# A change to a kernel

A Trainium2 kernel in Tile. Each change is traced through the code before it is run; then its result is given, and at the end why.

## The inputs

From the reference program:

~~~python
D_MODEL = 1024
BATCH = 1
SEQ = 1024
DEPTH = 1
PLE_DIM = 256
CONV_HEADS = 8
CONV_HEAD_DIM = 64
CONV_WIDTH = CONV_HEADS * CONV_HEAD_DIM
CONV_K = 3
MLA_HEADS = 8
Q_LORA = 256
KV_LORA = 128
QK_NOPE = 64
QK_ROPE = 32
V_HEAD = 64
MLA_WIDTH = MLA_HEADS * V_HEAD
D_MIX = CONV_WIDTH + MLA_WIDTH
D_IN = 3 * CONV_WIDTH + Q_LORA + KV_LORA + QK_ROPE
D_FF = 2816
FFN_CONV_K = 3
Q_BLOCK = 128
ROPE_THETA = 10000.0
EPS = 1e-6
kernel_name = "hybrid_shortconv_mla_convffn_ple"
_first_inputs = setup_inputs
_narrow_inputs = setup_inputs
~~~

The reference program's inputs, by name, type and shape:

~~~text
x: float32 [1, 1024, 1024]
p: float32 [1, 1, 1024, 256]
norm_mix_g: float32 [1, 1024]
w_in: float32 [1, 1024, 1952]
conv_w: float32 [1, 3, 512]
q_norm_g: float32 [1, 256]
w_uq: float32 [1, 256, 768]
kv_norm_g: float32 [1, 128]
w_ukv: float32 [1, 128, 1024]
w_o: float32 [1, 1024, 1024]
norm_ffn_g: float32 [1, 1024]
w_up: float32 [1, 1024, 5632]
ffn_conv_w: float32 [1, 3, 5632]
ffn_conv_b: float32 [1, 5632]
w_down: float32 [1, 2816, 1024]
ple_norm_g: float32 [1, 1024]
w_ple_gate: float32 [1, 1024, 1024]
w_ple_proj: float32 [1, 256, 1024]
final_norm_g: float32 [1024]
~~~

## The kernel

This version passes the check below.

~~~python
from contextlib import ExitStack
import concourse.bass as bass
import concourse.tile as tile
from concourse import mybir
from concourse._compat import with_exitstack
F32 = mybir.dt.float32
FR = mybir.dt.float32r
I32 = mybir.dt.int32
AF = mybir.ActivationFunctionType
ALU = mybir.AluOpType
AX = mybir.AxisListType
P = 128
S = 1024
D = 1024
H = 8
NC_ = D // P
NFF = 22
EPS = 1e-6
SCALE = 96.0 ** -0.5
GROUPS = [4, 4, 4, 4, 3, 3]
V_MIX, V_FFN, V_PLE, V_FIN, V_Q, V_KV, V_CW, V_FW, V_FB = 0, 8, 16, 24, 32, 34, 35, 47, 179
NV = 223
U_CONV, U_OC, U_OM, U_UP, U_GATE, U_PROJ = 0, 12, 16, 20, 64, 72
@with_exitstack
def tile_block(ctx, tc, xT, pT, wlat, wun, wdn, wuq, wukv, vecs, cst, out):
    nc = tc.nc
    mm = nc.tensor.matmul
    act = nc.scalar.activation
    tt = nc.vector.tensor_tensor
    ptt = nc.gpsimd.tensor_tensor
    stt = nc.vector.scalar_tensor_tensor
    ctx.enter_context(tc.manual_schedule(engines={mybir.EngineType.PE}))
    def pool(name, side, bufs=1):
        st = ExitStack()
        p = st.enter_context(tc.tile_pool(name=name, bufs=bufs, side=side, reuse_waits="tile"))
        return p, st.close
    const, const_done = pool("const", "left")
    wp, wp_done = pool("wp", "left", 2)
    tmp, tmp_done = pool("tmp", "left", 4)
    ps = ctx.enter_context(tc.tile_pool(name="ps", bufs=2, space=bass.MemoryType.PSUM))
    dram = ctx.enter_context(tc.tile_pool(name="dram", bufs=1, space=bass.MemoryType.DRAM))
    f = lambda t: t.bitcast(F32)
    HALF = [slice(0, 512), slice(512, 1024)]
    tpool = [tmp]
    def ft(dt=F32, shape=None):
        return tpool[0].tile(shape or [P, S], dt, name="tmp")
    def big():
        return ps.tile([P, S], F32, name="big")
    def small():
        return ps.tile([P, 512], F32, name="small", bufs=4)
    def halves(p):
        return [p[:, s] for s in HALF]
    def pieces(acc):
        if isinstance(acc, list):
            return [(acc[i], HALF[i]) for i in range(2)]
        return [(acc, slice(0, S))]
    clock = [0.0]
    later = []
    def defer(us, fn):
        later.append((clock[0] + us, len(later), fn))
    def tick(us):
        clock[0] += us
        while True:
            due = [x for x in later if x[0] <= clock[0]]
            if not due:
                return
            x = min(due)
            later.remove(x)
            x[2]()
    def flush():
        while later:
            x = min(later)
            later.remove(x)
            x[2]()
    vec = const.tile([P, NV], F32, name="vec")
    nc.scalar.dma_start(out=vec, in_=vecs)
    ident = const.tile([P, P], F32, name="ident")
    ones = const.tile([P, 1], F32, name="ones")
    nc.vector.memset(ones, 1.0)
    eps = const.tile([P, 1], F32, name="eps")
    nc.vector.memset(eps, EPS)
    onesr = const.tile([P, P], FR, name="onesr")
    nc.vector.memset(f(onesr), 1.0)
    def vc(i):
        return vec[:, i:i + 1]
    def load_raw(src, n=1024, eng=None):
        raw = wp.tile([P, n], F32, name="wraw", bufs=3)
        (eng or nc.sync).dma_start(out=raw, in_=src)
        return raw
    def load_unit(src, n=1024):
        raw = load_raw(src, n)
        wh = wp.tile([P, n], FR, name="whi")
        wl = wp.tile([P, n], FR, name="wlo")
        act(out=wh, in_=raw, func=AF.Copy)
        ptt(out=wl, in0=raw, in1=f(wh), op=ALU.subtract)
        return wh, wl
    def gemm(acc, wh, wl, xh, xl, first, last, sl=HALF):
        hv = acc if isinstance(acc, list) else halves(acc)
        for p, s in zip(hv, sl):
            mm(p, wh, xh[:, s], start=first, stop=False)
        for p, s in zip(hv, sl):
            mm(p, wh, xl[:, s], start=False, stop=False)
        for p, s in zip(hv, sl):
            mm(p, wl, xh[:, s], start=False, stop=last)
        tick(0.00127 * sum(x.stop - x.start for x in sl))
    def blocks(acc, w, base, xh, xl, ks, n):
        for k in ks:
            c = slice((base + k) * P, (base + k) * P + P)
            gemm(acc, w[0][:, c], w[1][:, c], xh[k], xl[k], k == 0, k == n - 1)
    def unit_gemm(u, xh, xl, acc=None):
        w = load_unit(wun[u])
        acc = acc or big()
        blocks(acc, w, 0, xh, xl, range(8), 8)
        return acc
    def rsqrt(y, v, t, square):
        ts = nc.vector.tensor_scalar
        yi = y.bitcast(I32)
        ts(out=yi, in0=v.bitcast(I32), scalar1=1, scalar2=None, op0=ALU.logical_shift_right)
        ts(out=yi, in0=yi, scalar1=-1.0, scalar2=float(0x5F3759DF), op0=ALU.mult, op1=ALU.add)
        for _ in range(3):
            if square is None:
                stt(out=t, in0=y, scalar=-0.5, in1=y, op0=ALU.mult, op1=ALU.mult)
                tt(out=t, in0=t, in1=v, op=ALU.mult)
            else:
                square(out=t, in_=y, func=AF.Square)
                stt(out=t, in0=t, scalar=-0.5, in1=v, op0=ALU.mult, op1=ALU.mult)
            stt(out=y, in0=t, scalar=1.5, in1=y, op0=ALU.add, op1=ALU.mult)
    def rbc(ss, dim, r, wait, then, gap=0.5):
        n = ss.shape[1]
        sh = ft(FR)[:, 0:n]
        sl = ft(FR)[:, 0:n]
        nc.vector.tensor_copy(out=sh, in_=ss)
        tt(out=sl, in0=ss, in1=f(sh), op=ALU.subtract)
        q = ft()[:, 0:n]
        parts = [slice(c, min(c + 512, n)) for c in range(0, n, 512)]
        def part(i):
            s = parts[i]
            p = small()[:, 0:s.stop - s.start]
            mm(p, onesr, sh[:, s], start=True, stop=False)
            mm(p, onesr, sl[:, s], start=False, stop=True)
            act(out=ss[:, s], in_=p, func=AF.Identity, scale=1.0 / dim, bias=eps)
            rsqrt(r[:, s], ss[:, s], q[:, s], act)
            if i + 1 < len(parts):
                defer(gap, lambda: part(i + 1))
            else:
                then(r)
        defer(wait, lambda: part(0))
    def rbc_last(ss, dim, then):
        n = ss.shape[1] // P
        p8 = small()
        for t in range(n):
            mm(p8[:, t:t + 1], ss[:, t * P:t * P + P], ones, start=True, stop=True)
        v, y, t = [const.tile([P, n], F32, name=m) for m in ("rv", "ry", "rt")]
        nc.vector.tensor_scalar(out=v, in0=p8[:, 0:n], scalar1=1.0 / dim, scalar2=EPS, op0=ALU.mult, op1=ALU.add)
        rsqrt(y, v, t, None)
        p = small()[:, 0:n * P]
        for t in range(n):
            mm(p[:, t * P:t * P + P], y[:, t:t + 1].to_broadcast([P, P]), ident, start=True, stop=True)
        then(p)
    def conv3(src, w, bias):
        t = ft()
        if bias is None:
            act(out=t, in_=src, func=AF.Copy, scale=vc(w + 1))
        else:
            act(out=t, in_=src, func=AF.Identity, scale=vc(w + 1), bias=vc(bias))
        stt(out=t[:, 1:S], in0=src[:, 0:S - 1], scalar=vc(w), in1=t[:, 1:S], op0=ALU.mult, op1=ALU.add)
        stt(out=t[:, 0:S - 1], in0=src[:, 1:S], scalar=vc(w + 2), in1=t[:, 0:S - 1], op0=ALU.mult, op1=ALU.add)
        return t
    def split(src, hi, lo, eng=None):
        nc.scalar.copy(out=hi, in_=src)
        (eng or nc.gpsimd).tensor_tensor(out=lo, in0=src, in1=f(hi), op=ALU.subtract)
    def split_gain(x, g, hi, lo):
        act(out=hi, in_=x, func=AF.Copy, scale=g)
        stt(out=lo, in0=x, scalar=g, in1=f(hi), op0=ALU.mult, op1=ALU.subtract)
    def square_acc(ss, x, first, eng=None):
        if first:
            act(out=ss, in_=x, func=AF.Square)
        else:
            q = ft()[:, 0:x.shape[1]]
            act(out=q, in_=x, func=AF.Square)
            (eng or nc.gpsimd).tensor_tensor(out=ss, in0=ss, in1=q, op=ALU.add)
    def times(out_, acc, b):
        for p, s in pieces(acc):
            tt(out=out_[:, s], in0=p, in1=b[:, s], op=ALU.mult)
    latp, lat_done = pool("latp", "left")
    hp, h_done = pool("hp", "right")
    rawp, raw_done = pool("rawp", "right")
    qh = [latp.tile([P, S], FR, name=f"qh{i}") for i in range(2)]
    ql = [latp.tile([P, S], FR, name=f"ql{i}") for i in range(2)]
    kvh = latp.tile([P, S], FR, name="kvh")
    kvl = latp.tile([P, S], FR, name="kvl")
    T = latp.tile([P, S], F32, name="ropet")
    kth = [latp.tile([P, S], FR, name=f"kth{i}") for i in range(3)]
    ktl = [latp.tile([P, S], FR, name=f"ktl{i}") for i in range(3)]
    hh = [hp.tile([P, S], FR, name=f"hh{c}") for c in range(NC_)]
    hl = [hp.tile([P, S], FR, name=f"hl{c}") for c in range(NC_)]
    ss = rawp.tile([P, S], F32, name="ss")
    pq = [big(), big()]
    pkv = [small(), small()]
    pkr = [small(), small()]
    for c in range(NC_):
        raw = load_raw(wlat[c], 448)
        x = ft()
        if c == 0:
            for s in HALF:
                nc.sync.dma_start(out=x[:, s], in_=xT[c][:, s])
        else:
            nc.sync.dma_start(out=x, in_=xT[c])
        if c == 1:
            nc.sync.dma_start(out=ident, in_=cst[:, S:S + P])
        wh = wp.tile([P, 512], FR, name="whi")
        wl = wp.tile([P, 384], FR, name="wlo")
        nc.vector.tensor_copy(out=wh[:, 0:384], in_=raw[:, 0:384])
        nc.vector.tensor_copy(out=wh[:, 448:512], in_=raw[:, 384:448])
        for s in (HALF if c == 0 else [slice(0, S)]):
            split_gain(x[:, s], vc(V_MIX + c), hh[c][:, s], hl[c][:, s])
        tt(out=wl, in0=raw[:, 0:384], in1=f(wh)[:, 0:384], op=ALU.subtract)
        tt(out=wh[:, 384:448], in0=raw[:, 384:448], in1=f(wh)[:, 448:512], op=ALU.subtract)
        square_acc(ss, x, c == 0)
        a, z = c == 0, c == NC_ - 1
        gemm(pq[0], wh[:, 0:128], wl[:, 0:128], hh[c], hl[c], a, z)
        gemm(pq[1], wh[:, 128:256], wl[:, 128:256], hh[c], hl[c], a, z)
        gemm(pkv, wh[:, 256:384], wl[:, 256:384], hh[c], hl[c], a, z)
        for h in range(2):
            mm(pkr[h], wh[:, 384:512], hh[c][:, HALF[h]], start=a, stop=False)
        for h in range(2):
            mm(pkr[h], wh[:, 384:512], hl[c][:, HALF[h]], start=False, stop=z)
        tick(0.87)
    nc.sync.dma_start(out=T, in_=cst[:, 0:S])
    rawq = [rawp.tile([P, S], F32, name=f"rawq{i}") for i in range(2)]
    rawkv = rawp.tile([P, S], F32, name="rawkv")
    rawkr = rawp.tile([P, S], F32, name="rawkr")
    nc.vector.tensor_copy(out=rawq[0], in_=pq[0])
    nc.scalar.copy(out=rawq[1], in_=pq[1])
    krt = ft()
    for h in range(2):
        s = HALF[h]
        nc.scalar.copy(out=rawkv[:, s], in_=pkv[h])
        nc.scalar.copy(out=krt[64:128, s], in_=pkr[h][0:64])
        tt(out=rawkr[64:128, s], in0=pkr[h][64:128], in1=krt[64:128, s], op=ALU.add)
    def lat_norm(rows, dim, g, his, los):
        ssx = ft()
        for i, t in enumerate(rows):
            square_acc(ssx, t, i == 0)
        def then(r):
            for i, t in enumerate(rows):
                stt(out=t, in0=t, scalar=vc(g + i), in1=r, op0=ALU.mult, op1=ALU.mult)
                split(t, his[i], los[i])
        rbc(ssx, dim, rawp.tile([P, S], F32, name="rbc"), 9.0, then)
    r1 = [None]
    def lat_q():
        for t in rawq:
            ptt(out=t, in0=t, in1=r1[0], op=ALU.mult)
        lat_norm(rawq, 256, V_Q, qh, ql)
    def lat_kv():
        ptt(out=rawkv, in0=rawkv, in1=r1[0], op=ALU.mult)
        lat_norm([rawkv], 128, V_KV, [kvh], [kvl])
    def k_split(b, r, c, src):
        act(out=kth[b][r, c], in_=src, func=AF.Copy, scale=SCALE)
        stt(out=ktl[b][r, c], in0=src, scalar=SCALE, in1=f(kth[b])[r, c], op0=ALU.mult, op1=ALU.subtract)
    def lat_kr():
        tt(out=rawkr[64:128], in0=rawkr[64:128], in1=r1[0][64:128], op=ALU.mult)
        tt(out=rawkr[64:128], in0=rawkr[64:128], in1=T[64:128], op=ALU.mult)
        sw = ft()
        nc.scalar.copy(out=sw[64:96], in_=rawkr[96:128])
        nc.scalar.copy(out=sw[96:128], in_=rawkr[64:96])
        tt(out=sw[64:128], in0=sw[64:128], in1=rawkr[64:128], op=ALU.add)
        k_split(0, slice(64, 128), slice(0, S), sw[64:128])
        for i in range(1, 3):
            nc.vector.tensor_copy(out=kth[i][64:128], in_=f(kth[0])[64:128])
            nc.vector.tensor_copy(out=ktl[i][64:128], in_=f(ktl[0])[64:128])
    def set_r1(r):
        r1[0] = r
        defer(12, lat_q)
        defer(36, lat_kr)
        defer(44, lat_kv)
    rbc(ss, D, hp.tile([P, S], F32, name="rbc"), 6.0, set_r1)
    ycp, yc_done = pool("ycp", "left")
    yh, yl = [], []
    for b in range(4):
        pc = unit_gemm(U_CONV + 3 * b, hh, hl)
        t0 = ft()
        times(t0, pc, r1[0])
        pg = unit_gemm(U_CONV + 3 * b + 1, hh, hl)
        ptt(out=t0, in0=t0, in1=r1[0], op=ALU.mult)
        tt(out=t0, in0=pg, in1=t0, op=ALU.mult)
        t1 = conv3(t0, V_CW + 3 * b, None)
        ptt(out=t1, in0=t1, in1=r1[0], op=ALU.mult)
        pb = unit_gemm(U_CONV + 3 * b + 2, hh, hl)
        tt(out=t1, in0=pb, in1=t1, op=ALU.mult)
        a = ycp.tile([P, S], FR, name=f"ych{b}")
        z = ycp.tile([P, S], FR, name=f"ycl{b}")
        split(t1, a, z)
        yh.append(a)
        yl.append(z)
    flush()
    raw_done()
    h_done()
    yp, y_done = pool("yp", "right")
    atp, at_done = pool("atp", "right")
    YH = [yp.tile([P, S], FR, name=f"ymh{i}") for i in range(4)]
    YL = [yp.tile([P, S], FR, name=f"yml{i}") for i in range(4)]
    V = [atp.tile([P, H, P], FR, name=f"v{k}") for k in range(8)]
    kwh = atp.tile([P, 512], FR, name="kwh")
    kwl = atp.tile([P, 512], FR, name="kwl")
    raw = load_raw(wukv)
    vwh = wp.tile([P, 512], FR, name="whi")
    vwl = wp.tile([P, 512], FR, name="wlo")
    nc.scalar.copy(out=vwh, in_=raw[:, 512:1024])
    ptt(out=vwl, in0=raw[:, 512:1024], in1=f(vwh), op=ALU.subtract)
    nc.scalar.copy(out=kwh, in_=raw[:, 0:512])
    ptt(out=kwl, in0=raw[:, 0:512], in1=f(kwh), op=ALU.subtract)
    def v_chunk(k):
        c = slice(k * P, k * P + P)
        p = small()
        mm(p, kvh[:, c], vwh, start=True, stop=False)
        mm(p, kvh[:, c], vwl, start=False, stop=False)
        mm(p, kvl[:, c], vwh, start=False, stop=True)
        p3 = p.rearrange("p (h v) -> p h v", v=64)
        nc.scalar.copy(out=V[k][:, :, 0:64], in_=p3)
        tt(out=V[k][:, :, 64:128], in0=p3, in1=f(V[k])[:, :, 0:64], op=ALU.subtract)
        tick(0.65)
    def k_pair(h, n):
        p = small()
        c = slice(h * 64, h * 64 + P)
        gemm([p], kwh[:, c], kwl[:, c], kvh, kvl, True, True, [HALF[n]])
        for i in range(2):
            k_split((h + i) % 3, slice(0, 64), HALF[n], p[i * 64:i * 64 + 64])
    uq = [None]
    def q_head(h, n):
        if h % 2 == 0 and n == 0:
            uq[0] = load_unit(wuq[h // 2], 512)
        if n == 0:
            qT[h] = [atp.tile([P, S], FR, name=m, bufs=2) for m in ("qth", "qtl")]
        p = small()
        s = HALF[n]
        wh, wl = uq[0]
        for k in range(2):
            c = slice(k * 256 + (h % 2) * P, k * 256 + (h % 2) * P + P)
            gemm([p], wh[:, c], wl[:, c], qh[k], ql[k], k == 0, k == 1, [s])
        q = ft()[:, 0:512]
        tt(out=q, in0=p, in1=T[:, s], op=ALU.mult)
        split(q, qT[h][0][:, s], qT[h][1][:, s])
    qT = {}
    x1d = dram.tile([NC_, P, S], F32, name="x1d")
    for k in range(4):
        v_chunk(k)
    for d in range(NC_):
        if d % 2 == 0:
            w = load_unit(wun[U_OC + d // 2])
        x = ft()
        nc.sync.dma_start(out=x, in_=xT[d])
        p = big()
        blocks(p, w, d % 2 * 4, yh, yl, range(4), 4)
        tt(out=x, in0=p, in1=x, op=ALU.add)
        nc.sync.dma_start(out=x1d[d], in_=x)
        if d < 4:
            v_chunk(4 + d)
        if d in (3, 4):
            k_pair(0, d - 3)
        if d in (5, 6):
            q_head(0, d - 5)
    yc_done()
    ptp, pt_done = pool("ptp", "left", 2)
    E_ = {}
    PT = {}
    def scores(i):
        h = i // 8
        c = slice(i % 8 * P, i % 8 * P + P)
        qa, qz = qT[h]
        ka, kz = kth[h % 3], ktl[h % 3]
        p = big()
        for s in HALF:
            mm(p[:, s], qa[:, c], ka[:, s], start=True, stop=False)
        for s in HALF:
            mm(p[:, s], qa[:, c], kz[:, s], start=False, stop=False)
        for s in HALF:
            mm(p[:, s], qz[:, c], ka[:, s], start=False, stop=True)
        m = const.tile([P, 1], F32, name="mx", bufs=4)
        su = const.tile([P, 1], F32, name="sm", bufs=4)
        nc.vector.tensor_reduce(m, p, AX.X, ALU.max, negate=True)
        e = ft()
        act(out=e, in_=p, func=AF.Exp, bias=m, accum_out=su)
        nc.vector.reciprocal(out=su, in_=su)
        if i % 8 in (0, 2, 3, 5, 6):
            act(out=e, in_=e, func=AF.Copy, scale=su)
        else:
            nc.vector.tensor_scalar(out=e, in0=e, scalar1=su, scalar2=None, op0=ALU.mult)
        E_[i] = e
        tick(1.3)
    def transposes(i):
        if i % 2 == 0:
            PT[i // 2] = (ptp.tile([P, 8, 256], FR, name="pth"), ptp.tile([P, 8, 256], FR, name="ptl"))
        pth, ptl = PT[i // 2]
        e = E_.pop(i)
        qs = slice(i % 2 * P, i % 2 * P + P)
        for g in range(2):
            t = small().rearrange("p (k q) -> p k q", q=P)
            for k in range(4):
                nc.tensor.transpose(t[:, k, :], e[:, (g * 4 + k) * P:(g * 4 + k) * P + P], ident)
            ks = slice(g * 4, g * 4 + 4)
            nc.scalar.copy(out=pth[:, ks, qs], in_=t)
            tt(out=ptl[:, ks, qs], in0=t, in1=f(pth)[:, ks, qs], op=ALU.subtract)
        tick(0.87)
    def values(j):
        h = j // 4
        pth, ptl = PT.pop(j)
        o = small()[:, 0:256]
        for k in range(8):
            if k < 7:
                mm(o, V[k][:, h, :], pth[:, k, :], start=k == 0, stop=False)
            mm(o[0:64], V[k][:, h, 0:64], ptl[:, k, :], start=False, stop=False)
        mm(o, V[7][:, h, :], pth[:, 7, :], start=False, stop=True)
        b = slice(h % 2 * 64, h % 2 * 64 + 64)
        c = slice(j % 4 * 256, j % 4 * 256 + 256)
        y = yp.tile([P, 256], F32, name="yt", bufs=3)
        nc.scalar.copy(out=y[b], in_=o[64:128])
        tt(out=y[b], in0=o[0:64], in1=y[b], op=ALU.add)
        nc.vector.tensor_copy(out=YH[h // 2][b, c], in_=y[b])
        ptt(out=YL[h // 2][b, c], in0=y[b], in1=f(YH[h // 2])[b, c], op=ALU.subtract)
        tick(1.75)
    NT = 8 * H
    scores(0)
    scores(1)
    for i in range(NT):
        h = i // 8
        if i + 2 < NT:
            scores(i + 2)
        transposes(i)
        if i % 2 == 0 and i >= 2:
            values(i // 2 - 1)
        if i % 8 in (0, 1) and h % 2 == 1 and h < H - 1:
            k_pair(h + 1, i % 8)
        if i % 8 in (2, 4) and h < H - 1:
            q_head(h + 1, i % 8 // 2 - 1)
    at_done()
    pt_done()
    lat_done()
    xp, x_done = pool("xp", "left")
    x1 = [xp.tile([P, S], F32, name=f"x{c}") for c in range(NC_)]
    for d in range(NC_):
        nc.sync.dma_start(out=x1[d], in_=x1d[d])
    accs = {}
    ws = {}
    def out_mla(d, ks):
        if d % 2 == 0 and ks[0] == 0:
            ws[d // 2] = load_unit(wun[U_OM + d // 2])
        if d not in accs:
            accs[d] = [small(), small()] if d == 2 else big()
        blocks(accs[d], ws[d // 2], d % 2 * 4, YH, YL, ks, 4)
    out_mla(0, [0, 1, 2])
    out_mla(1, [0, 1, 2])
    values(NT // 2 - 1)
    out_mla(2, [0, 1, 2])
    ss = xp.tile([P, S], F32, name="ss")
    hh = [xp.tile([P, S], FR, name=f"hh{c}") for c in range(NC_)]
    hl = [xp.tile([P, S], FR, name=f"hl{c}") for c in range(NC_)]
    for d in range(NC_):
        out_mla(d, [3] if d < 3 else [0, 1, 2, 3])
        for p, s in pieces(accs[d]):
            tt(out=x1[d][:, s], in0=p, in1=x1[d][:, s], op=ALU.add)
        split_gain(x1[d], vc(V_FFN + d), hh[d], hl[d])
        square_acc(ss, x1[d], d == 0)
    y_done()
    gp, g_done = pool("gp", "right", 6)
    tmpb, tmpb_done = pool("tmpb", "right", 4)
    tpools = [tmp, tmpb]
    cnt = [0]
    r2 = [None]
    pend = []
    def ff_evac(c, j, acc, ab):
        a = ft()
        times(a, acc, r2[0])
        ab.append(conv3(a, V_FW + 3 * (2 * c + j), V_FB + 2 * c + j))
        if j == 0:
            act(out=ab[0], in_=ab[0], func=AF.Silu)
        else:
            g, u = ab
            tt(out=g, in0=g, in1=u, op=ALU.mult)
            a = gp.tile([P, S], FR, name="guh")
            z = gp.tile([P, S], FR, name="gul")
            split(g, a, z)
            done[c] = (a, z)
    def ff_chunk(c):
        ab = []
        tpool[0] = tmpb if c % 2 else tmp
        for j in range(2):
            acc = unit_gemm(U_UP + 2 * c + j, hh, hl, [small(), small()] if c == 1 and j == 0 else None)
            if r2[0] is None:
                pend.append((c, j, acc, ab))
            else:
                ff_evac(c, j, acc, ab)
    def set_r2(r):
        r2[0] = r
        while pend:
            ff_evac(*pend.pop(0))
    ph, wj = [], []
    def prep(src, lst):
        raw = load_raw(src)
        pair = (gp.tile([P, S], FR, name="guh"), gp.tile([P, S], FR, name="gul"))
        split(raw, *pair, nc.vector)
        lst.append(pair)
    done = {}
    rbc(ss, D, xp.tile([P, S], F32, name="rbc"), 9.0, set_r2)
    nxt = 0
    col = 0
    c0 = 0
    for g, n in enumerate(GROUPS):
        last = g == len(GROUPS) - 1
        ahead = c0 + n + 1 if g < len(GROUPS) - 2 else NFF
        while nxt < ahead:
            ff_chunk(nxt)
            nxt += 1
        for d in range(NC_):
            if last and d in (0, 1, 3):
                prep(*[(pT[0], ph), (pT[1], ph), None, (wun[U_PROJ], wj)][d])
            if d % 2 == 0:
                w = load_unit(wdn[:, col:col + 2 * n * P], 2 * n * P)
                col += 2 * n * P
            p = big()
            blocks(p, w, d % 2 * n, [done[c0 + k][0] for k in range(n)], [done[c0 + k][1] for k in range(n)], range(n), n)
            tt(out=x1[d], in0=p, in1=x1[d], op=ALU.add)
            if last:
                if d == 0:
                    ss = xp.tile([P, S], F32, name="ss")
                    hh, hl = [], []
                hh.append(xp.tile([P, S], FR, name=f"hh{d}"))
                hl.append(xp.tile([P, S], FR, name=f"hl{d}"))
                split_gain(x1[d], vc(V_PLE + d), hh[d], hl[d])
                square_acc(ss, x1[d], d == 0)
        c0 += n
    prep(wun[U_PROJ + 1], wj)
    r3 = [None]
    gate_pend = []
    PARTS = [(0, 512), (512, 768), (768, 1024)]
    sf = [xp.tile([P, b - a], F32, name=f"sf{i}") for i, (a, b) in enumerate(PARTS)]
    def gate_evac(i, d, pg, pj):
        a, b = PARTS[i]
        s = slice(a, b)
        g = ft()[:, 0:b - a]
        tt(out=g, in0=pg, in1=r3[0][:, s], op=ALU.mult)
        act(out=g, in_=g, func=AF.Sigmoid)
        tt(out=g, in0=pj, in1=g, op=ALU.mult)
        tt(out=x1[d][:, s], in0=x1[d][:, s], in1=g, op=ALU.add)
        square_acc(sf[i], x1[d][:, s], d == 0, nc.vector)
    def set_r3(r):
        r3[0] = r
        while gate_pend:
            gate_evac(*gate_pend.pop(0))
    def final(i):
        a, b = PARTS[i]
        def run(r):
            def put(d):
                o = x1[d][:, a:b]
                stt(out=o, in0=o, scalar=vc(V_FIN + d), in1=r, op0=ALU.mult, op1=ALU.mult)
                (nc.scalar if b == S and d % 2 else nc.sync).dma_start(out=out[d][:, a:b], in_=o)
            for d in range(NC_):
                if b == S:
                    put(d)
                else:
                    defer(1.0 + 2.2 * d, lambda d=d: put(d))
        return run
    rbc(ss, D, xp.tile([P, S], F32, name="rbc"), 8.0, set_r3)
    for i, (a, b) in enumerate(PARTS):
        s = slice(a, b)
        for d in range(NC_):
            w = load_unit(wun[U_GATE + d])
            if i == 0 and d in (2, 3):
                pg, pj = small(), small()
            else:
                p = big()
                pg, pj = p[:, 0:b - a], p[:, 512:512 + b - a]
            for k in range(2):
                c = slice((d % 4 * 2 + k) * P, (d % 4 * 2 + k) * P + P)
                gemm([pj], wj[d // 4][0][:, c], wj[d // 4][1][:, c], ph[k][0], ph[k][1], k == 0, k == 1, [s])
            for k in range(NC_):
                c = slice(k * P, k * P + P)
                gemm([pg], w[0][:, c], w[1][:, c], hh[k], hl[k], k == 0, k == NC_ - 1, [s])
            if r3[0] is None:
                gate_pend.append((i, d, pg, pj))
            else:
                gate_evac(i, d, pg, pj)
        if b < S:
            rbc(sf[i], D, xp.tile([P, b - a], F32, name="rf"), 5.0, final(i))
        else:
            rbc_last(sf[i], D, final(i))
    flush()
    tmpb_done()
    g_done()
    x_done()
    tmp_done()
    wp_done()
    const_done()
def _constants():
    import numpy as np
    dim = 32
    pos = np.arange(S, dtype=np.float32)
    inv = (np.float32(10000.0) ** (-np.arange(0, dim, 2, dtype=np.float32) / np.float32(dim))).astype(np.float32)
    ang = pos[None, :] * inv[:, None]
    cos, sin = np.cos(ang), np.sin(ang)
    c = np.zeros((P, S + P), np.float32)
    c[0:64, 0:S] = 1.0
    c[64:80, 0:S] = cos
    c[80:96, 0:S] = cos
    c[96:112, 0:S] = -sin
    c[112:128, 0:S] = sin
    c[:, S:] = np.eye(P, dtype=np.float32)
    return c
def kernel(**inputs):
    import numpy as np
    import concourse.bacc as bacc
    from concourse.bass_utils import run_bass_kernel_spmd
    a = {k: np.asarray(v) for k, v in inputs.items()}
    cat = np.concatenate
    def chunks(w):
        return w.reshape(-1, P, w.shape[1])
    def unit(w):
        return np.ascontiguousarray(chunks(w).transpose(1, 0, 2)).reshape(P, -1)
    def units_dk(w, per):
        k, n = w.shape[0] // P, w.shape[1] // P
        t = w.reshape(k, P, n // per, per, P).transpose(2, 1, 3, 0, 4)
        return [t[i].reshape(P, -1) for i in range(n // per)]
    w_in, w_o, w_up, w_dn = a["w_in"][0], a["w_o"][0], a["w_up"][0], a["w_down"][0]
    us = []
    for b in range(4):
        for o in (0, 1024, 512):
            us.append(unit(w_in[:, o + b * P:o + b * P + P]))
    us += units_dk(w_o[0:512], 2)
    us += units_dk(w_o[512:1024], 2)
    for c in range(NFF):
        for o in (0, NFF * P):
            us.append(unit(w_up[:, o + c * P:o + c * P + P]))
    dn = []
    c0 = 0
    for n in GROUPS:
        dn += units_dk(w_dn[c0 * P:(c0 + n) * P], 2)
        c0 += n
    for d in range(NC_):
        us.append(unit(a["w_ple_gate"][0][:, d * P:d * P + P]))
    us += units_dk(a["w_ple_proj"][0], 4)
    def swap(w):
        return cat([w[..., 16:32], w[..., 0:16]], -1)
    kr = w_in[:, 1920:1952]
    wlat = cat([w_in[:, 1536:1952], swap(kr)], 1).reshape(NC_, P, 448)
    uq = a["w_uq"][0].reshape(2, P, H, 96)
    uq = cat([uq, swap(uq[..., 64:96])], -1)
    uq = uq.reshape(2, P, 4, 256).transpose(2, 1, 0, 3).reshape(4, P, 512)
    ukv = a["w_ukv"][0].reshape(P, H, 2, 64).transpose(0, 2, 1, 3).reshape(P, 1024)
    def col(v):
        return v.reshape(-1, P).T
    def convw(w):
        n = w.shape[1] // P
        return w.reshape(3, n, P).transpose(2, 1, 0)
    fw = convw(a["ffn_conv_w"][0]).reshape(P, 2, NFF, 3).transpose(0, 2, 1, 3).reshape(P, -1)
    fb = col(a["ffn_conv_b"][0]).reshape(P, 2, NFF).transpose(0, 2, 1).reshape(P, -1)
    vecs = cat([col(a["norm_mix_g"][0]), col(a["norm_ffn_g"][0]), col(a["ple_norm_g"][0]),
                col(a["final_norm_g"]), col(a["q_norm_g"][0]), col(a["kv_norm_g"][0]),
                convw(a["conv_w"][0]).reshape(P, -1), fw, fb], 1)
    arrs = {
        "xT": a["x"][0].T.reshape(NC_, P, S),
        "pT": a["p"][0, 0].T.reshape(2, P, S),
        "wlat": wlat,
        "wun": np.stack(us),
        "wdn": cat(dn, 1),
        "wuq": uq,
        "wukv": ukv,
        "vecs": vecs,
        "cst": _constants(),
    }
    nc = bacc.Bacc("TRN2", target_bir_lowering=False, num_devices=1, dynamic_dma_scratch_size=1024)
    arrays, args = {}, []
    for k, v in arrs.items():
        v = np.ascontiguousarray(v)
        assert v.dtype == np.float32
        arrays[f"in_{k}_dram"] = v
        args.append(nc.dram_tensor(f"in_{k}_dram", v.shape, F32, kind="ExternalInput").ap())
    args.append(nc.dram_tensor("out_0_dram", (NC_, P, S), F32, kind="ExternalOutput").ap())
    with tile.TileContext(nc, schedule_with_timeline_sim=True) as tc:
        tile_block(tc, *args)
    r = run_bass_kernel_spmd(nc, [arrays], core_ids=[0])
    o = r.results[0]["out_0_dram"]
    return np.ascontiguousarray(o.reshape(D, S).T).reshape(1, S, D)
~~~

## The check

Each version is built for the chip and then run in the instruction-level simulator with its race detector on. The run must end, and the outputs must be finite and agree with the reference within bounds. A version can fail by a data race, a semaphore race, a deadlock, NaN or inf, wrong values, a read of memory that it has not written, or a refusal by the build. The simulator fills memory that was never written with NaN and refuses most reads of bytes that still belong to an earlier tile. Tile gives a tile its slot at its first write; tiles of one tag take their slots in the order in which the code first writes them, while other ready work may be reordered; a deadlock over slots is found when the kernel is built.

## Change 1, to the kernel above

~~~diff
--- before.py
+++ after.py
@@ -112,23 +112,19 @@
         acc = acc or big()
         blocks(acc, w, 0, xh, xl, range(8), 8)
         return acc
-    def rsqrt(y, v, t, square):
+    def rsqrt(y, v, t):
         ts = nc.vector.tensor_scalar
         yi = y.bitcast(I32)
         ts(out=yi, in0=v.bitcast(I32), scalar1=1, scalar2=None, op0=ALU.logical_shift_right)
         ts(out=yi, in0=yi, scalar1=-1.0, scalar2=float(0x5F3759DF), op0=ALU.mult, op1=ALU.add)
         for _ in range(3):
-            if square is None:
-                stt(out=t, in0=y, scalar=-0.5, in1=y, op0=ALU.mult, op1=ALU.mult)
-                tt(out=t, in0=t, in1=v, op=ALU.mult)
-            else:
-                square(out=t, in_=y, func=AF.Square)
-                stt(out=t, in0=t, scalar=-0.5, in1=v, op0=ALU.mult, op1=ALU.mult)
+            act(out=t, in_=y, func=AF.Square)
+            stt(out=t, in0=t, scalar=-0.5, in1=v, op0=ALU.mult, op1=ALU.mult)
             stt(out=y, in0=t, scalar=1.5, in1=y, op0=ALU.add, op1=ALU.mult)
-    def rbc(ss, dim, r, wait, then, gap=0.5):
+    def rbc(ss, dim, r, wait, then, gap=0.5, sh=None, sl=None):
         n = ss.shape[1]
-        sh = ft(FR)[:, 0:n]
-        sl = ft(FR)[:, 0:n]
+        sh = sh or ft(FR)[:, 0:n]
+        sl = sl or ft(FR)[:, 0:n]
         nc.vector.tensor_copy(out=sh, in_=ss)
         tt(out=sl, in0=ss, in1=f(sh), op=ALU.subtract)
         q = ft()[:, 0:n]
@@ -139,7 +135,7 @@
             mm(p, onesr, sh[:, s], start=True, stop=False)
             mm(p, onesr, sl[:, s], start=False, stop=True)
             act(out=ss[:, s], in_=p, func=AF.Identity, scale=1.0 / dim, bias=eps)
-            rsqrt(r[:, s], ss[:, s], q[:, s], act)
+            rsqrt(r[:, s], ss[:, s], q[:, s])
             if i + 1 < len(parts):
                 defer(gap, lambda: part(i + 1))
             else:
@@ -152,7 +148,11 @@
             mm(p8[:, t:t + 1], ss[:, t * P:t * P + P], ones, start=True, stop=True)
         v, y, t = [const.tile([P, n], F32, name=m) for m in ("rv", "ry", "rt")]
         nc.vector.tensor_scalar(out=v, in0=p8[:, 0:n], scalar1=1.0 / dim, scalar2=EPS, op0=ALU.mult, op1=ALU.add)
-        rsqrt(y, v, t, None)
+        act(out=t, in_=v, func=AF.Sqrt)
+        nc.vector.reciprocal(out=y, in_=t)
+        stt(out=t, in0=y, scalar=-0.5, in1=y, op0=ALU.mult, op1=ALU.mult)
+        tt(out=t, in0=t, in1=v, op=ALU.mult)
+        stt(out=y, in0=t, scalar=1.5, in1=y, op0=ALU.add, op1=ALU.mult)
         p = small()[:, 0:n * P]
         for t in range(n):
             mm(p[:, t * P:t * P + P], y[:, t:t + 1].to_broadcast([P, P]), ident, start=True, stop=True)
@@ -239,14 +239,14 @@
         nc.scalar.copy(out=krt[64:128, s], in_=pkr[h][0:64])
         tt(out=rawkr[64:128, s], in0=pkr[h][64:128], in1=krt[64:128, s], op=ALU.add)
     def lat_norm(rows, dim, g, his, los):
-        ssx = ft()
         for i, t in enumerate(rows):
-            square_acc(ssx, t, i == 0)
+            square_acc(ss, t, i == 0)
         def then(r):
             for i, t in enumerate(rows):
                 stt(out=t, in0=t, scalar=vc(g + i), in1=r, op0=ALU.mult, op1=ALU.mult)
                 split(t, his[i], los[i])
-        rbc(ssx, dim, rawp.tile([P, S], F32, name="rbc"), 9.0, then)
+        r = rawp.tile([P, S], F32, name="rbc")
+        defer(14.0, lambda: rbc(ss, dim, r, 6.0, then, sh=kth[1], sl=kth[2]))
     r1 = [None]
     def lat_q():
         for t in rawq:
@@ -271,9 +271,9 @@
             nc.vector.tensor_copy(out=ktl[i][64:128], in_=f(ktl[0])[64:128])
     def set_r1(r):
         r1[0] = r
-        defer(12, lat_q)
-        defer(36, lat_kr)
-        defer(44, lat_kv)
+        defer(10, lat_q)
+        defer(42, lat_kv)
+        defer(80, lat_kr)
     rbc(ss, D, hp.tile([P, S], F32, name="rbc"), 6.0, set_r1)
     ycp, yc_done = pool("ycp", "left")
     yh, yl = [], []
@@ -304,8 +304,8 @@
     kwh = atp.tile([P, 512], FR, name="kwh")
     kwl = atp.tile([P, 512], FR, name="kwl")
     raw = load_raw(wukv)
-    vwh = wp.tile([P, 512], FR, name="whi")
-    vwl = wp.tile([P, 512], FR, name="wlo")
+    vwh = atp.tile([P, 512], FR, name="vwh")
+    vwl = atp.tile([P, 512], FR, name="vwl")
     nc.scalar.copy(out=vwh, in_=raw[:, 512:1024])
     ptt(out=vwl, in0=raw[:, 512:1024], in1=f(vwh), op=ALU.subtract)
     nc.scalar.copy(out=kwh, in_=raw[:, 0:512])
@@ -416,7 +416,7 @@
         y = yp.tile([P, 256], F32, name="yt", bufs=3)
         nc.scalar.copy(out=y[b], in_=o[64:128])
         tt(out=y[b], in0=o[0:64], in1=y[b], op=ALU.add)
-        nc.vector.tensor_copy(out=YH[h // 2][b, c], in_=y[b])
+        nc.gpsimd.tensor_copy(out=YH[h // 2][b, c], in_=y[b])
         ptt(out=YL[h // 2][b, c], in0=y[b], in1=f(YH[h // 2])[b, c], op=ALU.subtract)
         tick(1.75)
     NT = 8 * H
@@ -540,9 +540,13 @@
         g = ft()[:, 0:b - a]
         tt(out=g, in0=pg, in1=r3[0][:, s], op=ALU.mult)
         act(out=g, in_=g, func=AF.Sigmoid)
+        if b == S and d == NC_ - 1:
+            act(out=const.tile([P, 1], F32, name="warm"), in_=g[:, 0:1], func=AF.Sqrt)
         tt(out=g, in0=pj, in1=g, op=ALU.mult)
         tt(out=x1[d][:, s], in0=x1[d][:, s], in1=g, op=ALU.add)
         square_acc(sf[i], x1[d][:, s], d == 0, nc.vector)
+        if b == S and d < 3:
+            act(out=x1[d][:, s], in_=x1[d][:, s], func=AF.Copy, scale=vc(V_FIN + d))
     def set_r3(r):
         r3[0] = r
         while gate_pend:
@@ -550,15 +554,21 @@
     def final(i):
         a, b = PARTS[i]
         def run(r):
+            if b == S:
+                rs = ft()[:, 0:b - a]
+                nc.scalar.copy(out=rs, in_=r)
             def put(d):
                 o = x1[d][:, a:b]
-                stt(out=o, in0=o, scalar=vc(V_FIN + d), in1=r, op0=ALU.mult, op1=ALU.mult)
+                if b == S and d < 3:
+                    ptt(out=o, in0=o, in1=rs, op=ALU.mult)
+                else:
+                    stt(out=o, in0=o, scalar=vc(V_FIN + d), in1=r, op0=ALU.mult, op1=ALU.mult)
                 (nc.scalar if b == S and d % 2 else nc.sync).dma_start(out=out[d][:, a:b], in_=o)
             for d in range(NC_):
                 if b == S:
                     put(d)
                 else:
-                    defer(1.0 + 2.2 * d, lambda d=d: put(d))
+                    defer(6.0 + 2.4 * d, lambda d=d: put(d))
         return run
     rbc(ss, D, xp.tile([P, S], F32, name="rbc"), 8.0, set_r3)
     for i, (a, b) in enumerate(PARTS):
~~~

### Trace

1. The diff, hunk by hunk.
   - `rsqrt` loses its `square` parameter and always squares with `act`.
   - `rbc` gains `sh` and `sl`, defaulting to two `tmp` tiles.
   - `rbc_last` uses Sqrt, reciprocal and one Newton step on `rv`, `ry`, `rt`.
   - `lat_norm` reuses `ss` instead of a `tmp` tile and defers `rbc` by 14, with `kth[1]` and `kth[2]` as scratch.
   - `set_r1` defers become 10 (q), 42 (kv), 80 (kr).
   - `vwh`, `vwl` move from `wp` to `atp` under new tags.
   - The `YH` copy moves to GpSimd.
   - `gate_evac` gains a one-column Sqrt into a `const` tile `warm`, and an in-place gain for the last part, d<3.
   - `final` gains `rs` and a GpSimd multiply for d<3. Deferred stores become 6.0+2.4d.

2. `rsqrt`: the only remaining caller passes `y, v, t`, and the old one passed `act` as `square`. The instructions are unchanged. The old `None` path is replaced inline in `rbc_last`, so no caller is left with four arguments.

3. `rbc_last`: t = sqrt(v), y = 1/t, t = -0.5·y·y, t = t·v, y = (t+1.5)·y. This is one Newton step for v^-0.5. v is a mean square plus EPS, so it is positive. The Trainium skill's ScalarE page measures sqrt at 58 ULP on [1,2) but warns of a loose 65536 ULP budget. A relative error e becomes about 1.5e² after the step, so even 65536 ULP (about 0.8%) would leave about 1e-4, and the measured figure leaves almost nothing. `v` is written by `tensor_scalar` before Sqrt reads it. This closes.

4. Does the shared `ss` get overwritten while still needed? The clock decides code order. One 1024-column gemm ticks 1.3005 and the conv loop has 12·8 = 96 such ticks, 124.8 in all. Counting from the loop's start:
   - mixing norm: part 0 due 6.0, run at tick 5 (6.50); part 1 due 7.0, run at tick 6 (7.80), which calls `set_r1`.
   - `lat_q` due 17.8, tick 14 (18.21); its `rbc` due 32.21, tick 25 (32.51); part 0 tick 30 (39.02); part 1 tick 31 (40.32), then `then`.
   - `lat_kv` due 49.8, tick 39 (50.72); `rbc` tick 50 (65.03); parts at ticks 55 and 56 (72.83).
   - `lat_kr` due 87.8, tick 68 (88.43).

   All end before tick 96, so `flush()` before `raw_done()` has nothing to run. `ss` is rewritten at tick 14 after its last read at tick 6, and at tick 39 after tick 31. Every access goes through one tile, so Tile orders WAR and RAW. `times(t0, pc, r1[0])` comes after tick 8, with `r1` set at tick 6.

5. Does name binding catch the wrong `ss`? `lat_norm` closes over `tile_block`'s `ss`, which is rebound only at `ss = xp.tile(...)`, long after tick 50. `r` is local to each `lat_norm` call. The two `rawp` tiles tagged `rbc` share one slot: the first is last read at tick 31, the second first written at tick 55. The order is sequential.

6. Scratch in `kth[1]`, `kth[2]`: `rbc` writes all 128 partitions with `tensor_copy(out=sh, in_=ss)` and the subtract, shapes [128,1024] FR as before. The matmuls read `sh[:, s]` at ticks 30, 31, 55, 56. `lat_kr` writes rows 64:128 at tick 68, after those reads. Rows 0:64 of each are rewritten by `k_split((h + i) % 3, slice(0, 64), ...)` before `scores` of that head. For head 1, `k_pair(0, n)` writes `kth[0]` and `kth[1]`; for head 2, `k_pair(2, n)` writes `kth[2]` and `kth[0]`. Scratch does not survive. `sh or ft(FR)` tests a tile's truth; no printed line defines that test. An ordinary object, or one with length 128, is true; if it were false, the fallback would still compute the right sums.

7. Slots of `tmp` (4): the old `lat_norm` held `ssx`, `sh`, `sl`, `q`. Now it holds only the short square temporary and `q`. PE order places the norm's matmuls at ticks 30, 31, 55, 56, after their producers were written in code. No new cycle appears.

8. Space for `vwh`, `vwl`, added up. Left in attention: const about 2368 (padded to 32, `warm` included), `wp` 28672, `tmp` 16384, `latp` 53248, `ycp` or `ptp` 32768 = 133440. Right: `yp` 32768+3072 = 35840; `atp` V 32768, kw 4096, vw 4096, q 16384 = 57344. Total 226624. The conv phase has the same left 133440 and right 69632 (`hp`) + 24576 (`rawp`) = 94208, total 227648, which was 227616 before. So the attention phase stays below a peak already accepted; the peak itself grows by 32 bytes for `warm`. Active SBUF of 229376 less the 1024 scratch is 228352, leaving a few hundred bytes. It fits.

9. `vwh` and `vwl` are written by `nc.scalar.copy` and `ptt` before `v_chunk(0)`; widths of 512 match.

10. `YH` copy on GpSimd: source `y[b]` and destination are both SBUF, both on the same 64 partitions. FR output from this engine already occurs in `ptt(out=wl...)`. The next `ptt` reads `YH`. The Trainium skill's GPSIMD page warns that consecutive Pool instructions do not synchronise the cores when partitions cross; here the partitions match and Tile tracks the dependence anyway.

11. `gate_evac`: for d<3 and the last part, the square is taken first, then x1 is scaled in place by V_FIN. `final` then multiplies by `rs` alone, so the gain is applied once; d≥3 keeps the combined form. Parts 0 and 1 take the old branch because `b == S` is false. `warm` reads sigmoid output, finite and nonnegative, and nobody reads it. The following multiply overwrites `g` after that read, as a tracked WAR.

12. `rs`: GpSimd cannot read PSUM, and `r` is a PSUM `small` tile. `nc.scalar.copy(out=rs, in_=r)` puts it in SBUF, [128,256], matching `o`. A ScalarE read beside VectorE reads of that bank could collide, as the PSUM page warns; Tile serializes same-bank pairs, so this closes.

13. Later stores: do they outlive `rf`, one slot shared by parts 0 and 1? Part 1 lasts 80 ticks of 0.325 = 26.0. Part 0's norm runs near 5.2, and d=7 is due at 5.2+6+16.8 = 28.0. The second `rf` tile is named at 26.0 but first written near 31. The last old read precedes it. Part 1's d=7 is due near 28 of a 26 phase, so the final `flush()` runs it, before `x_done()`. No output is lost, and its columns 512:768 are disjoint from the last part's.

14. Weighing: no fault was found. The riskiest new access is the full-height scratch write to `kth[1]` and `kth[2]`; it closes on `defer(80, lat_kr)` landing at tick 68, after the last norm at tick 56, and on `k_split` for the lower rows. Residual doubt rests on the truth test of a tile in `sh or` and on the margin of a few hundred bytes. The forecast is that the version passes.

Verdict before the run: it passes the check (chance of passing: 87 in 100).

### Result

The version passed the check.

## Why change 1 passed

A near version deadlocked:

~~~text
DeadlockException: Deadlock detected!
Tile tmp_603 (needed by I-604, InstActivation from kernel.py::163) is waiting for a slot of tag 'tmp' (without tag= or offset=, a tile's tag is its name) of pool 'tmp' (bufs=4); all of that tag's slots are held by tmp_531, tmp_590, tmp_596, tmp_597.
Tile big_746 (needed by I-747, InstMatmult from kernel.py::100) is waiting for a slot of tag 'big' (without tag= or offset=, a tile's tag is its name) of pool 'ps' (bufs=2); all of that tag's slots are held by big_614, big_674.
[cut]
~~~

From that version to this one:

~~~diff
--- before.py
+++ after.py
@@ -122,8 +122,8 @@
             stt(out=t, in0=t, scalar=-0.5, in1=v, op0=ALU.mult, op1=ALU.mult)
             stt(out=y, in0=t, scalar=1.5, in1=y, op0=ALU.add, op1=ALU.mult)
-    def rbc(ss, dim, r, wait, then, gap=0.5):
+    def rbc(ss, dim, r, wait, then, gap=0.5, sh=None, sl=None):
         n = ss.shape[1]
-        sh = ft(FR)[:, 0:n]
-        sl = ft(FR)[:, 0:n]
+        sh = sh or ft(FR)[:, 0:n]
+        sl = sl or ft(FR)[:, 0:n]
         nc.vector.tensor_copy(out=sh, in_=ss)
         tt(out=sl, in0=ss, in1=f(sh), op=ALU.subtract)
@@ -240,12 +240,12 @@
         tt(out=rawkr[64:128, s], in0=pkr[h][64:128], in1=krt[64:128, s], op=ALU.add)
     def lat_norm(rows, dim, g, his, los):
-        ssx = ft()
         for i, t in enumerate(rows):
-            square_acc(ssx, t, i == 0)
+            square_acc(ss, t, i == 0)
         def then(r):
             for i, t in enumerate(rows):
                 stt(out=t, in0=t, scalar=vc(g + i), in1=r, op0=ALU.mult, op1=ALU.mult)
                 split(t, his[i], los[i])
-        rbc(ssx, dim, rawp.tile([P, S], F32, name="rbc"), 20.0, then)
+        r = rawp.tile([P, S], F32, name="rbc")
+        defer(14.0, lambda: rbc(ss, dim, r, 6.0, then, sh=kth[1], sl=kth[2]))
     r1 = [None]
     def lat_q():
@@ -272,7 +272,7 @@
     def set_r1(r):
         r1[0] = r
-        defer(12, lat_q)
-        defer(40, lat_kr)
-        defer(52, lat_kv)
+        defer(10, lat_q)
+        defer(42, lat_kv)
+        defer(80, lat_kr)
     rbc(ss, D, hp.tile([P, S], F32, name="rbc"), 6.0, set_r1)
     ycp, yc_done = pool("ycp", "left")
~~~

The tightest place is the four `tmp` slots during the conv loop.

In the near version `lat_norm` wrote `ssx = ft()`, and `rbc` at once wrote `sh` and `sl` with a wait of 20.0. Counting 1.30 per gemm, `lat_q` runs at tick 16 and its two parts at ticks 32 and 33. From tick 16 the slots hold `t0`, `ssx`, `sh` and `sl`; `conv3`'s `t` finds none. Likely these are the message's tmp_531, tmp_590, tmp_596, tmp_597 and waiting tmp_603. `sh` and `sl` are freed only by part 1's matmuls at tick 33, behind unit 5's first gemm on PE. That gemm needs a third `big` (likely big_746), while the two held wait for `tmp`.

Now `square_acc(ss, t, i == 0)` and `sh=kth[1], sl=kth[2]` take all three long-lived tiles out of `tmp`. Only a square temporary and `q` remain, both short-lived.

The borrowed scratch stays sound because `defer(80, lat_kr)` lands at tick 68, after the last norm at tick 56. In the original kernel, 9.0 put both parts at ticks 23 and 24, inside unit 3, so no third `big` was needed. The rule (slots at first write, code order per tag) comes from the stated check; the exhausted tags come from the message.

On a chip. No chip run of this version is shown, and a pass in the simulator leaves that open.

The trace in hindsight. Step 7 decided it: the old code held `ssx`, `sh`, `sl`, `q`, the new one only a square temporary and `q`. It is thin, though: it ends on "No new cycle appears" without counting the conv loop's `t0` and `t` or the two `big` slots, which is where the near version locked. Step 14 ranks the `kth` scratch as riskiest; that is a real risk, but not the one the near run exposed. Ticks 14, 25, 30, 31, 39, 50, 55, 56, 68 and the totals 226624 and 227648 recount. The pass settles that the kernel fits and that `sh or ft(FR)` builds and works; it does not show whether step 6's fallback ran, and step 8 names no source for its padding rule.

To carry over. When a change delays the matmuls that free scratch tiles, count that tag's slots against the surrounding loop's needs, and count how many accumulators PE must obtain before those matmuls.
